# A change to a kernel

A Trainium2 kernel in raw Bass. Each change is traced through the code before it is run; then its result is given, and at the end why.

## The inputs

From the reference program:

~~~python
D_MODEL = 1024
BATCH = 1
SEQ = 512
DEPTH = 1
GRID_W = 64
CTX_LEN = 256
MIX_W = D_MODEL
NA_HEADS = 8
NA_HEAD_DIM = 64
NA_W = NA_HEADS * NA_HEAD_DIM
NA_KH = 8
NA_KW = 16
SGU_GROUPS = 8
SGU_W = MIX_W - NA_W
SGU_GROUP_DIM = SGU_W // SGU_GROUPS
SGU_CHUNK = 128
IN_COLS = 3 * NA_W + 2 * SGU_W
N_GROUPS = 4
EXPERTS_PER_GROUP = 4
N_EXPERTS = N_GROUPS * EXPERTS_PER_GROUP
TOP_K = 2
D_EXPERT = D_MODEL // 2
N_MOD = 6
EPS = 1e-6
DEPTH_2 = 2
D_MIX = D_MODEL
D_CONV = D_MIX // 4
D_LRU = D_MIX // 4
D_ATTN = D_MIX // 2
CONV_KERNEL = 31
LRU_HEADS = 4
LRU_HEAD_DIM = D_LRU // LRU_HEADS
LRU_CONV = 4
LRU_C = 8.0
HEAD_DIM = 64
N_Q_HEADS = D_ATTN // HEAD_DIM
N_KV_HEADS = 2
GQA_REP = N_Q_HEADS // N_KV_HEADS
KV_DIM = N_KV_HEADS * HEAD_DIM
WINDOW = 128
BLOCK = 128
REL_BUCKETS = 32
REL_MAX_DIST = 128
D_FF = 2816
ALPHA = (2.0 * DEPTH_2) ** 0.25
BETA = (8.0 * DEPTH_2) ** -0.25
LN_EPS = 1e-5
D_IN = 2 * D_CONV + 2 * D_LRU + D_ATTN + 2 * KV_DIM
def setup_inputs(seed=0):
    out = dict(first_inputs(seed))
    for name, value in second_inputs(seed + 1).items():
        if name != "x":
            out[name + "_2"] = value
    return out
def setup_inputs(seed=0):
    import zlib
    import numpy as np
    out = dict(_drawn_inputs(seed))
    spreads = {}
    factors = {'q_gain': 8.0,
     'k_gain': 8.0,
     'rpb': 8.0,
     'sgu_ln': 200.0,
     'sgu_b': 200.0,
     'out_gain': 16.587,
     'rg_b': 200.0,
     're_b': 200.0,
     'conv_dw_b_2': 8.0,
     'conv_ln_g_2': 3.138,
     'conv_ln_b_2': 8.0,
     'lru_conv_b_2': 3.857,
     'lru_ba_2': 64.0,
     'lru_bx_2': 31.638,
     'attn_sinks_2': 23.436,
     'rg_w': 2.889,
     're_w': 3.533,
     'w1': 2.746,
     'rel_bias_2': 2.782}
    for name, (base, spread) in spreads.items():
        noise = np.random.default_rng([zlib.crc32(name.encode()), seed]).standard_normal(out[name].shape)
        drawn = base * np.exp(spread * noise) if base else spread * noise
        out[name] = __import__('jax').numpy.asarray(drawn.astype(out[name].dtype))
    for name, factor in factors.items():
        out[name] = (out[name] * factor).astype(out[name].dtype)
    return out
~~~

## The kernel

This version passes the check below. Parts that the changes do not touch are left out, as marked.

~~~python
import concourse.bass as bass
from concourse import mybir
from contextlib import ExitStack
import numpy as np
import math
f32 = mybir.dt.float32
f32r = mybir.dt.float32r
ALU = mybir.AluOpType
ACT = mybir.ActivationFunctionType
AX = mybir.AxisListType
ds = bass.ds
P = 128
SEQ = 512
D = 1024
KC = D // P
TB = SEQ // P
HALF = 512
LAYERS = 2
D_FF = 2816
FC = D_FF // P
# ... lines 21 to 23 left out
N_DOWN = FC
# ... lines 25 to 29 left out
CONV_K = 31
LRU_K = 4
LRU_C = 8.0
QH = 8
BAND = 2 * P
NEG = -1e30
REL_BUCKETS = 32
REL_MAX_DIST = 128
DIST = 3 * P
# ... lines 39 to 45 left out
RP = 2 * GRID - 1
NDR = 15
# ... lines 48 to 52 left out
GROUPS, EPG, EXPERTS = 4, 4, 16
D_EXP = 512
MAX_BLOCKS = 23
# ... lines 56 to 60 left out
        self.at, self.pairs, self.slot = at, pairs, at % 2
# ... lines 62 to 67 left out
        self.nc, self.A, self.PS = nc, A, PS
        self.rows = nc.dram_tensor("dist_rows", [QH, P, DIST], f32, kind="Internal").ap()
# ... lines 70 to 72 left out
        self.loaded, self.widened, self.product, self.ready, self.stored = [sem("dist_" + n) for n in ("loaded", "widened", "product", "ready", "stored")]
# ... lines 74 to 94 left out
def shared(nc, ctx):
    S = Shared()
    sb = lambda n, shape, dt=f32: ctx.enter_context(nc.sbuf_tensor(n, shape, dt))
    sem = lambda n: ctx.enter_context(nc.semaphore(n))
    S.xtok = sb("xtok", [P, TB, D])
    S.xT_hi = sb("xT_hi", [P, KC, SEQ], f32r)
    S.xT_lo = sb("xT_lo", [P, KC, SEQ], f32r)
    S.raw = sb("w_raw", [P, 4, D])
    S.whi = sb("w_part_hi", [P, 2, D], f32r)
    S.wlo = sb("w_part_lo", [P, 2, D], f32r)
    S.ident = sb("identity", [P, P])
    S.PS = ctx.enter_context(nc.psum_tensor("PS", [P, 8, 512], f32))
    S.w_loaded = [sem("w_loaded0"), sem("w_loaded1")]
    S.w_hi, S.w_lo, S.w_used = sem("w_hi_ready"), sem("w_lo_ready"), sem("w_used")
    return S
def first_block(nc, ctx0, S, A, stop=None):
    xtok, xT_hi, xT_lo, raw, whi, wlo, ident, PS = S.xtok, S.xT_hi, S.xT_lo, S.raw, S.whi, S.wlo, S.ident, S.PS
    w_loaded, w_hi, w_lo, w_used = S.w_loaded, S.w_hi, S.w_lo, S.w_used
    ctx = ctx0.enter_context(ExitStack())
# ... lines 114 to 117 left out
    def sb(c, n, shape, dt=f32):
        return c.enter_context(nc.sbuf_tensor(n, shape, dt))
    def load_tile(sp, t, src):
        if t.plus(-1) > 0:
            sp.wait_ge(w_lo, t.plus(-1))
        sp.dma_start(raw[:, t.slot, :].rearrange("p (a n) -> p a n", n=src.shape[-1]), src).then_inc(w_loaded[t.slot], 16)
    def split_hi(t):
        nc.scalar.wait_ge(w_loaded[t.slot], t.loads())
        if t.plus(-1) > 0:
            nc.scalar.wait_ge(w_used, t.plus(-1))
        nc.scalar.activation(whi[:, t.slot, :], raw[:, t.slot, :], ACT.Copy).then_inc(w_hi, 1)
    def split_lo(t):
        nc.vector.wait_ge(w_hi, t.plus(1))
        nc.vector.tensor_tensor(wlo[:, t.slot, :], raw[:, t.slot, :], whi[:, t.slot, :].bitcast(f32), ALU.subtract).then_inc(w_lo, 1)
    def product(out, a, a_at, b, b_at, first, last):
        nc.tensor.matmul(out, a[0][a_at], b[0][b_at], start=first, stop=False)
        nc.tensor.matmul(out, a[0][a_at], b[1][b_at], start=False, stop=False)
        return nc.tensor.matmul(out, a[1][a_at], b[0][b_at], start=False, stop=last)
    W = (whi, wlo)
    XT = (xT_hi, xT_lo)
# ... lines 138 to 144 left out
    ys = nc.dram_tensor("expert_rows", [MAX_BLOCKS * P, D], f32, kind="Internal").ap()
    xs_rows = nc.dram_tensor("slot_rows", [(MAX_BLOCKS + 1) * P, D], f32, kind="Internal").ap()
# ... lines 147 to 187 left out
        def _(pool):
            nc.gpsimd.memset(sc4[:, :, 2:4], 0.0)
            nc.gpsimd.memset(eps6[:, :], EPS)
            pool.drain().then_inc(s_rps, 1)
        @block.scalar
        def _(act):
            def rows_out(n):
                act.wait_ge(a_used, KC * (n + 1) - WHOLE)
                nc.scalar.activation(five_rows[0:4, n, :], PS[0:4, rows_bank[n]:rows_bank[n] + 2, :].rearrange("p a n -> p (a n)"), ACT.Copy).then_inc(s_rows, 1)
# ... lines 197 to 292 left out
    hsum = sb(proj, "head_sums", [P, 3, TB * 8])
# ... lines 294 to 302 left out
        kc, of_ctx = i % KC, i // KC
# ... lines 304 to 307 left out
        src, b, s, (hi, _), full = chunk(i)
# ... lines 309 to 314 left out
        nc.scalar.activation(hi, src, ACT.Identity, bias=b, scale=s).then_inc(hi1, 1)
    def modulate_dve(dve, i):
        src, b, s, (hi, lo), full = chunk(i)
# ... lines 318 to 337 left out
        first = 4 * ((n // 4 + 1) % 2) + (2 if n >= 20 else 0)
# ... lines 339 to 582 left out
    S.distance_rows = DistanceRows(nc, raw, sem, A, PS)
# ... lines 584 to 597 left out
        half, kp = n // 4, MERGE_ROWS[n % 4]
# ... lines 599 to 805 left out
        def _(pool):
            nc.gpsimd.memset(sqb[:, 0:2, :], 0.0).then_inc(s_z2, 1)
            pool.wait_ge(s_z2, 1)
            pool.dma_start(xs_rows.rearrange("(j p) d -> p j d", p=P),
                           sqb[:, 0:2, :].rearrange("p a n -> p (a n)").unsqueeze(1).to_broadcast([P, MAX_BLOCKS + 1, D])).then_inc(s_xsz, 16)
            pool.wait_ge(s_xsz, 16)
        @block.sync
        def _(sp):
            for n in range(2, 8):
                w_out_tile(sp, n)
            for k, row in enumerate((1, 0)):
                sp.wait_ge(w_lo, N_WIN + 7 + k)
                sp.dma_start(raw[:, k, :], late_rows[row, :].partition_broadcast(P)).then_inc(s_late_in, 16)
            sp.wait_ge(s_late_in, 32)
# ... lines 820 to 894 left out
            def transposes(i):
                kc = MERGE_ORDER[i]
                src = ug if kc >= 4 else ona
                for b in range(TB):
                    to = PS[:, 4 + i % 4, b * P:(b + 1) * P] if kc >= 4 else PS[:, 4 + i % 4, :].rearrange("p (r b c) -> p b r c", b=TB, r=NB_ROWS)[:, b]
                    last = nc.tensor.transpose(to, src[:, b, (kc % 4) * P:(kc % 4 + 1) * P], ident[:, :])
                last.then_inc(tr5, 1)
# ... lines 902 to 930 left out
    moe = ExitStack()
    hf = sb(moe, "h_ffn", [P, TB, D])
    slots = sb(moe, "slots", [P, 2, TB])
    slot_i = sb(moe, "slot_index", [P, 2, TB], mybir.dt.int32)
    gates = sb(moe, "gates", [P, 2, TB])
    gf_row = sb(moe, "gf_row", [P, D])
    plan = sb(moe, "plan", [P, 32], mybir.dt.int32)
    RAW, PART, FIRST, NT = 12, 6, 8, 12
    raw_more = sb(moe, "expert_w_raw", [P, RAW - 4, D])
# ... lines 940 to 946 stand in the diff
    def load_down(sp, s, e, k):
        src = A["w2"][0, e, k * P:(k + 1) * P, :].rearrange("a (k p) n -> p (a k) n", p=P)
        sp.dma_start(e_raw(s).rearrange("p (a n) -> p a n", n=D), src).then_inc(e_ld[s % RAW], 16)
    xs_tok = sb(moe, "slot_tokens", [P, D])
# ... lines 951 to 957 stand in the diff
        sem("ex_" + n) for n in ("hi", "lo", "used", "rows_scattered", "rows_loaded", "rows_tr", "rows_hi", "rows_lo", "silu", "hid", "tr",
                                 "hT_hi", "hT_lo", "y", "store", "all_stored")]
    e_half, e_half_hi, e_half_lo = [sem("ex_first_half_" + n) for n in ("tr", "hi", "lo")]
    class At:
        def __init__(self, j, n, back=0, turns=None):
# ... lines 963 to 966 left out
            done = n + 1 if self.first else FIRST + n + 1
# ... lines 968 to 970 left out
    def tail(engine):
        near, last = [engine.value_load(plan[0:1, at:at + 1], min_val=EXPERTS - 2, max_val=MAX_BLOCKS) for at in (26, 25)]
        return lambda n: At(None, n, turns=near), lambda n: At(None, n, turns=last), last
    def wait_lo(engine, t):
        engine.wait_ge(e_lo, t.done)
    def expert_lo(t):
        nc.vector.wait_ge(e_hi, t.done)
        nc.vector.tensor_tensor(e_wlo(t.slot), e_raw(t.slot), e_whi(t.slot).bitcast(f32), ALU.subtract).then_inc(e_lo, 1)
    def scatter(i):
        k, b = i // TB, i % TB
        nc.gpsimd.indirect_dma_start(out=xs_rows[:, :], out_offset=bass.IndirectOffsetOnAxis(ap=slot_i[:, k, b:b + 1], axis=0), in_=hf[:, b, :], in_offset=None).then_inc(e_sc, 16)
# ... lines 982 to 989 left out
    lower = sb(rt, "before", [P, P])
# ... lines 991 to 1008 left out
    with nc.Block() as block:
        @block.sync
        def _(sp):
            for d, n in ((rw[:, :, :], "router_w"), (lower[:, :], "before"), (first4[:, :], "first4"), (jrow[:, :], "jrow")):
# ... lines 1013 to 1025 stand in the diff
            nc.gpsimd.memset(ones[:, :], 1.0)
            nc.gpsimd.memset(unit16[:, :], 1.0)
# ... lines 1028 to 1033 left out
        def _(act):
            def expert_hi(n):
                t = At(0, n)
                act.wait_ge(e_ld[t.slot % RAW], t.loads)
                nc.scalar.activation(e_whi(t.slot), e_raw(t.slot), ACT.Copy).then_inc(e_hi, 1)
            for kc in range(0, KC, 2):
                act.wait_ge(q_tr, kc + 1)
                nc.scalar.activation(hfT[:, kc, :], PS[:, kc, :], ACT.Copy).then_inc(q_ev, 1)
# ... lines 1042 to 1086 left out
        def _(dve):
# ... lines 1088 to 1204 left out
            TT(gates[:, 1, :], gates[:, 0, :], r1[:, 2, :], ALU.mult)
            for n in range(2, 4):
                expert_lo(At(0, n))
            dve.wait_ge(gf_loaded, 16)
# ... lines 1209 to 1427 stand in the diff
UP_HEAD = 4
TAIL = 8
FFN_TILES, FFN_USES = 66, 82
DOWN_SECOND = [0, 1, 2, 3, 6, 7, 4, 5]
# ... lines 1432 to 1434 left out
CUT = SEQ // 2
class Part:
    def __init__(self, n, hi, lo, used, free, first=0, turns=0):
        self.n, self.hi, self.lo = n, hi, lo
        self.made = n + 1 + 4 * turns
        self.room = n - 3 + 4 * turns
        self.loads = 16 * (n // 4 + 1) + 16 * turns
        self.used, self.first = used + 4 * turns, first
        self.free = free + 4 * turns if free else None
def second_block(nc, ctx, S, A, out):
    xtok, xT_hi, xT_lo, ident, PS = S.xtok, S.xT_hi, S.xT_lo, S.ident, S.PS
    whi, wlo = S.whi, S.wlo
    def sem(n):
        return ctx.enter_context(nc.semaphore(n))
    def sb(c, n, shape, dt=f32):
        return c.enter_context(nc.sbuf_tensor(n, shape, dt))
    flat = lambda t: t.rearrange("p a n -> p (a n)")
    raw = [S.raw[:, k, :] for k in range(4)]
    w_loaded = [sem(f"w2_loaded{k}") for k in range(4)]
    w_hi, w_lo, w_used = sem("w2_hi_ready"), sem("w2_lo_ready"), sem("w2_used")
    def load_tile(sp, t, src):
        if t.n >= 4:
            sp.wait_ge(w_lo, t.room)
        sp.dma_start(raw[t.n % 4].rearrange("p (a n) -> p a n", n=src.shape[-1]), src).then_inc(w_loaded[t.n % 4], 16)
    def split_hi(t):
        nc.scalar.wait_ge(w_loaded[t.n % 4], t.loads)
        if t.free is not None:
            nc.scalar.wait_ge(w_used, t.free)
        nc.scalar.activation(t.hi, raw[t.n % 4], ACT.Copy).then_inc(w_hi, 1)
    def split_lo(t):
        nc.vector.wait_ge(w_hi, t.made)
        nc.vector.tensor_tensor(t.lo, raw[t.n % 4], t.hi.bitcast(f32), ALU.subtract).then_inc(w_lo, 1)
    def product(out, a, a_at, b, b_at, first, last):
        nc.tensor.matmul(out, a[0][a_at], b[0][b_at], start=first, stop=False, skip_group_check=True)
        nc.tensor.matmul(out, a[0][a_at], b[1][b_at], start=False, stop=False, skip_group_check=True)
        return nc.tensor.matmul(out, a[1][a_at], b[0][b_at], start=False, stop=last, skip_group_check=True)
    XT = (xT_hi, xT_lo)
    ln_var, ln_rstd, ln_done = [sem("ln_" + n) for n in ("var_ready", "rstd_ready", "rows_normalised")]
    tr_done, xT_hi_ready, xT_ready = sem("rows_turned"), sem("xT_hi_ready"), sem("xT_ready")
    rows_loaded = sem("rows_loaded")
    FIRST = [0, 66, 88, 154, 220, 242]
# ... lines 1476 to 1483 left out
    def ffn_tile(s, k, h=None, tail=None, turns=0):
# ... lines 1485 to 1493 left out
        first, used = u + k + 9, u + 52 + N_DOWN + DOWN_SECOND.index(place) + 1
# ... lines 1495 to 1514 left out
    def up_src(l, j, g, i):
        w = (A["ffn_w_gate_2"], A["ffn_w_up_2"])[g]
        return w[l, j, :, ds(i * P, P)].rearrange("(k p) n -> p k n", p=P)
    def down_src(l, j, n):
        half, kp = n // (FC // 2), n % (FC // 2)
# ... lines 1520 to 1526 left out
        half, kp = n // 4, MOUT_ORDER[n % 4]
        return A["w_out_2"][l, kp * 2 * P:(kp + 1) * 2 * P, half * HALF:(half + 1) * HALF].rearrange("(k p) n -> p k n", p=P)
    class Unplaced:
        def __init__(self, n):
            self.n, self.room = n, n - 3
# ... lines 1532 to 1566 left out
    def ln_finish_dve(dve, s, half, rows_done=None):
# ... lines 1568 to 1580 left out
    def turned(half, kc):
        return PS[:, 4 + kc % 4, kc // 4 * CUT:(kc // 4 + 1) * CUT], slice(half * CUT, (half + 1) * CUT)
# ... lines 1583 to 1590 stand in the diff
            last.then_inc(tr_done, 1)
    def turn_act(act, s, half, kc):
        src, cols = turned(half, kc)
        n = (2 * s + half) * KC
        act.wait_ge(tr_done, n + min(2 * kc + 2, KC))
        if kc >= 4:
            act.wait_ge(xT_ready, n + kc - 3)
        nc.scalar.activation(xT_hi[:, kc, cols], src, ACT.Copy).then_inc(xT_hi_ready, 1)
    def turn_dve(dve, s, half, kc):
        src, cols = turned(half, kc)
        n = (2 * s + half) * KC
        dve.wait_ge(xT_hi_ready, n + kc + 1)
        nc.vector.tensor_tensor(xT_lo[:, kc, cols], src, xT_hi[:, kc, cols].bitcast(f32), ALU.subtract).then_inc(xT_ready, 1)
    F = {n: sem(f"ffn_{n}") for n in ("silu_done", "sum_done", "h_hi_ready", "h_ready")}
# ... lines 1605 to 1655 stand in the diff
    meanvar = sb(ctx, "ln_meanvar", [P, TB, 2])
    rstd = sb(ctx, "ln_rstd", [P, TB])
    eps = sb(ctx, "ln_eps", [P, 1])
    sinks = sb(ctx, "sinks", [P, QH])
    ones_ch = sb(ctx, "ones_channels", [P, P])
    def ffn(s):
# ... lines 1662 to 1664 left out
        with ExitStack() as c:
            h_hi = sb(c, f"h_hi{s}", [P, FC, SEQ], f32r)
            h_lo = sb(c, f"h_lo{s}", [P, FC, SEQ], f32r)
            silu = sb(c, f"silu{s}", [P, 2, SEQ])
            hsum = sb(c, f"hsum{s}", [P, 2, SEQ])
            H = (h_hi, h_lo)
# ... lines 1671 to 1676 stand in the diff
                    whole = q >= 2 * UP_HEAD
# ... lines 1678 to 1685 left out
                    self.done = q0 + q + 1 + 2 * turns
            with nc.Block() as block:
# ... lines 1688 to 1698 stand in the diff
                    with sp.Fori(0, (FC - UP_HEAD) // 2) as ii:
                        for k in range(4):
                            load_tile(sp, T(2 * UP_HEAD + k, ii), up_src(l, j, k % 2, ii * 2 + UP_HEAD + k // 2))
# ... lines 1702 to 1704 left out
                    if final:
                        rows = out[0].rearrange("(b p) d -> p b d", p=P)
                        for b in range(TB):
                            sp.wait_ge(rows_final, b + 1)
                            sp.dma_start(rows[:, b, :], xtok[:, b, :]).then_inc(stored, 16)
                        sp.wait_ge(stored, 16 * TB)
                @block.scalar
                def _(act):
                    def unit(w):
                        act.wait_ge(w_used, w.gate)
                        if w.q >= 2:
                            act.wait_ge(f["sum_done"], w.done - 2)
# ... lines 1717 to 1725 stand in the diff
                        ln_root_act(act, s - 1, 1)
                        split_hi(T(3))
                    unit(Unit(0))
# ... lines 1729 to 1759 left out
                def _(dve):
                    V = nc.vector
                    def unit(w):
                        dve.wait_ge(f["silu_done"], w.done)
                        dve.wait_ge(w_used, w.up)
# ... lines 1765 to 1773 stand in the diff
                        split_lo(T(3))
                        ln_finish_dve(dve, s - 1, 1)
                    unit(Unit(0))
# ... lines 1777 to 1819 left out
                def _(pe):
                    def unit(w, half=None):
                        for g, t in enumerate(w.tiles):
                            pe.wait_ge(w_lo, t.made)
                            if w.q >= 2:
                                pe.wait_ge(f["sum_done"], w.done - 2)
                            elif w.q == 1 and s:
                                pe.wait_ge(ln_var, 2 * s)
                            for kc in range(KC):
                                if half is not None and g == 0:
# ... lines 1830 to 1840 stand in the diff
                    unit(Unit(4), 1)
                    for q in range(5, 8):
                        unit(Unit(q))
# ... lines 1844 to 1846 left out
                    def down(n, blocks, last_of_second=False):
                        half, kp = n // (FC // 2), n % (FC // 2)
                        t = T(N_UP + n)
                        pe.wait_ge(w_lo, t.made)
# ... lines 1851 to 1857 left out
                        last.then_inc(w_used, 1)
# ... lines 1859 to 1862 left out
                    for n in range(N_DOWN - TAIL, N_DOWN):
                        down(n, (0, 1))
                    for at, place in enumerate(DOWN_SECOND):
# ... lines 1866 to 1871 stand in the diff
        "probs_out", "scores_read", "ptr_done", "pt_out0", "pt_out1", "tanh_out", "table_in", "gated_in", "q_lo", "v_turned", "diags", "glu_whole", "taps_done", "conv_ready", "mult_sq", "mult_out", "o_done", "o_out", "otr_done", "half0_read", "chain_a", "chain_b")}
    def mixer(s):
# ... lines 1874 to 1877 left out
        with ExitStack() as c:
# ... lines 1879 to 2170 left out
                def _(sp):
                    for n in range(4):
                        load_tile(sp, Unplaced(TO(0).n + n), mout_src(l, n))
                @block.gpsimd
                def _(pool):
                    nc.gpsimd.tensor_tensor(xc[:, :, :], xc[:, :, :], i_g[:, :, :], ALU.mult).then_inc(m["gated_in"], 1)
# ... lines 2177 to 2321 left out
            with nc.Block() as block:
                @block.sync
                def _(sp):
                    for n in range(4, N_MOUT):
                        load_tile(sp, TO(n), mout_src(l, n))
                    ahead.load(sp)
# ... lines 2328 to 2382 left out
                def _(pe):
# ... lines 2384 to 2387 left out
                    def out_rows(n, blocks, start, stop):
# ... lines 2389 to 2401 left out
                        last.then_inc(w_used, 1)
# ... lines 2403 to 2409 left out
                    transposes(pe, s + 1, 0)
# ... lines 2411 to 2417 stand in the diff
            ffn(s)
# ... lines 2419 to 2447 left out
    rows = np.full((8, NDR, RP + 1), NEG, np.float32)
    rows[:, :, GRID - KW:GRID + KW - 1] = g("rpb")[0]
    qr, qc, kr, kc = np.ogrid[0:NB_ROWS, 0:QCOLS, 0:NB_ROWS, 0:WCOLS]
# ... lines 2451 to 2465 left out
    rows = [g("conv_dw_w_2")] + [g(n)[:, None] for n in ("conv_dw_b_2", "conv_ln_g_2", "conv_ln_b_2")] + [g("lru_conv_w_2")] + [
        g(n)[:, None] for n in ("lru_conv_b_2", "lru_ba_2", "lru_bx_2", "lru_lambda_2")]
# ... lines 2468 to 2472 left out
        S = shared(nc, ctx)
# ... lines 2474 to 2486 left out
~~~

## The check

Each version is built for the chip and then run in the instruction-level simulator with its race detector on. The run must end, and the outputs must be finite and agree with the reference within bounds. A version can fail by a data race, a semaphore race, a deadlock, NaN or inf, wrong values, a read of memory that it has not written, or a refusal by the build. The simulator fills memory that was never written with NaN and refuses most reads of bytes that still belong to an earlier tile. The race detector takes semaphore waits and drains, with what follows from them, as order. Queue order serves between TensorE's matmuls and transposes, except in the row-tile case below; on another engine it does not order a compute instruction's write after an earlier compute instruction's read, whatever the distance. It also counts as data races, when nothing orders them, two engines on one PSUM bank and 32-partition quadrant, reads included; two matmuls from different row tiles of one tiling mode into one bank and quadrant; and two Pool instructions in which different Q7 cores both read or both write the same 16 partitions, the cores being counted from each operand's start partition. A wait on an engine's compute instruction covers its earlier compute instructions. Most reads of SBUF or PSUM bytes last written under another tensor's name are refused, padding included.

## Change 1, to the kernel above

~~~diff
--- before.py
+++ after.py
@@ -940,7 +940,9 @@
     e_ld = [sem(f"ex_loaded{k}") for k in range(RAW)]
     def e_raw(s):
         s %= RAW
-        return raw_more[:, s, :] if s < RAW - 4 else raw[:, (s - RAW + 6) % 4, :]
+        if 4 <= s < 8:
+            return raw[:, (s - 2) % 4, :]
+        return raw_more[:, s if s < 4 else s - 4, :]
     def load_up(sp, s, e, n):
         src = A["w1" if n < 4 else "w3"][0, e, n % 4 * 2 * P:(n % 4 + 1) * 2 * P, :].rearrange("a (p k) n -> p (a k) n", p=P)
         sp.dma_start(e_raw(s).rearrange("p (a n) -> p a n", n=D_EXP), src).then_inc(e_ld[s % RAW], 16)
@@ -951,7 +953,7 @@
     flat_hi, flat_lo = (t[:, :, :].rearrange("p k n -> p (k n)").rearrange("p (s n) -> p s n", n=D) for t in (xT_hi, xT_lo))
     def part(flat, more, s):
         s %= PART
-        return flat[:, s, :] if s < 4 else more[:, s - 4, :]
+        return more[:, s, :] if s < 2 else flat[:, s - 2, :]
     e_whi = lambda s: part(flat_hi, whi, s)
     e_wlo = lambda s: part(flat_lo, wlo, s)
     e_hi, e_lo, e_used, e_sc, e_xs, e_xt, e_xh, e_xl, e_sl, e_hd, e_tr, e_hh, e_hl, e_y, e_st, e_all = [
@@ -1013,13 +1015,13 @@
                 sp.dma_start(d, A[n]).then_inc(q_ld, 16)
             sp.dma_start(rbT[0:4, :], A["rg_b"][0].unsqueeze(1)).then_inc(q_ld, 16)
             sp.dma_start(rbT[4:20, :], A["re_b"][0].rearrange("g e -> (g e)").unsqueeze(1)).then_inc(q_ld, 16)
-            for n in range(FIRST):
+            for n in range(FIRST - 2):
                 load_up(sp, n, slice(0, 1), n)
-            for n in range(RAW - FIRST - 2):
+            for n in range(RAW - FIRST):
                 load_up(sp, FIRST + n, slice(1, 2), n)
             sp.wait_ge(q_n, TB)
-            for n in range(RAW - FIRST - 2, RAW - FIRST):
-                load_up(sp, FIRST + n, slice(1, 2), n)
+            for n in range(FIRST - 2, FIRST):
+                load_up(sp, n, slice(0, 1), n)
             sp.dma_start(gf_row[:, :], late_rows[2, :].partition_broadcast(P)).then_inc(gf_loaded, 16)
         @block.gpsimd
         def _(pool):
@@ -1209,219 +1211,220 @@
     rt.close()
     ex = ExitStack()
     KE = D_EXP // P
+    yb = sb(ex, "y_buf", [P, D])
     xs_hi = sb(ex, "rows_T_hi", [P, KC, P], f32r)
     xs_lo = sb(ex, "rows_T_lo", [P, KC, P], f32r)
     sl = sb(ex, "silu_e", [P, D_EXP])
     hid = sb(ex, "hidden_e", [P, D_EXP])
     hT_hi = sb(ex, "hidden_T_hi", [P, KE, P], f32r)
     hT_lo = sb(ex, "hidden_T_lo", [P, KE, P], f32r)
-    yb = sb(ex, "y_buf", [P, D])
     XS, HT = (xs_hi, xs_lo), (hT_hi, hT_lo)
-    with nc.Block() as block:
-        @block.sync
-        def _(sp):
-            def rows(j):
-                sp.dma_start(xs_tok[:, :], xs_rows[ds(j * P, P), :]).then_inc(e_xs, 16)
-            for n in range(RAW - FIRST, FIRST):
-                wait_lo(sp, At(0, n - RAW + FIRST))
-                load_up(sp, FIRST + n, slice(1, 2), n)
-            n_blocks = sp.value_load(plan[0:1, 24:25], min_val=EXPERTS, max_val=MAX_BLOCKS)
-            Near, Last, before_last = tail(sp)
-            sp.wait_ge(e_xt, 1)
-            sp.wait_ge(e_sc, 16 * 2 * TB)
-            rows(1)
+    def experts_sp(sp, first_tile):
+        def rows(j):
+            sp.dma_start(xs_tok[:, :], xs_rows[ds(j * P, P), :]).then_inc(e_xs, 16)
+        for n in range(RAW - FIRST, FIRST):
+            wait_lo(sp, At(0, n - RAW + FIRST))
+            load_up(sp, FIRST + n, slice(1, 2), n)
+        n_blocks = sp.value_load(plan[0:1, 24:25], min_val=EXPERTS, max_val=MAX_BLOCKS)
+        Near, Last, before_last = tail(sp)
+        sp.wait_ge(e_xt, 1)
+        sp.wait_ge(e_sc, 16 * 2 * TB)
+        rows(1)
+        for k in range(4):
+            wait_lo(sp, At(0, k + 4))
+            load_down(sp, FIRST + 8 + k, slice(0, 1), k)
+        with sp.Fori(2, n_blocks) as j:
+            e = sp.value_load(plan[0:1, ds(j, 1)], min_val=0, max_val=EXPERTS - 1)
+            for n in range(8):
+                wait_lo(sp, At(j, n, 1))
+                load_up(sp, FIRST + n, ds(e, 1), n)
+                if n == 3:
+                    sp.wait_ge(e_xt, j)
+                    rows(j)
+            e = sp.value_load(plan[0:1, ds(j - 1, 1)], min_val=0, max_val=EXPERTS - 1)
             for k in range(4):
-                wait_lo(sp, At(0, k + 4))
-                load_down(sp, FIRST + 8 + k, slice(0, 1), k)
-            with sp.Fori(2, n_blocks) as j:
-                e = sp.value_load(plan[0:1, ds(j, 1)], min_val=0, max_val=EXPERTS - 1)
-                for n in range(8):
-                    wait_lo(sp, At(j, n, 1))
-                    load_up(sp, FIRST + n, ds(e, 1), n)
-                    if n == 3:
-                        sp.wait_ge(e_xt, j)
-                        rows(j)
-                e = sp.value_load(plan[0:1, ds(j - 1, 1)], min_val=0, max_val=EXPERTS - 1)
-                for k in range(4):
-                    wait_lo(sp, At(j, 8 + k, 1))
-                    load_down(sp, FIRST + 8 + k, ds(e, 1), k)
-            sp.wait_ge(e_xt, n_blocks)
-            rows(n_blocks)
-            e = sp.value_load(plan[0:1, ds(n_blocks - 1, 1)], min_val=0, max_val=EXPERTS - 1)
-            for k in range(4):
-                wait_lo(sp, Near(k))
-                load_down(sp, FIRST + k, ds(e, 1), k)
-        @block.gpsimd
-        def _(pool):
-            for i in range(5, 2 * TB):
-                scatter(i)
-            pool.wait_ge(e_all, 1)
-        @block.tensor
-        def _(pe):
-            def rows_T(n, more):
-                if more:
-                    pe.wait_ge(e_xs, 16 * n - 16)
-                for kc in range(KC):
-                    if kc == KC // 2 and not more:
-                        last.then_inc(e_half, 1)
-                    last = nc.tensor.transpose(PS[:, kc // 4, (kc % 4) * P:(kc % 4 + 1) * P], xs_tok[:, kc // 2 * 2 * P:(kc // 2 + 1) * 2 * P].rearrange("t (p k) -> t k p", k=2)[:, kc % 2, :], ident[:, :])
-                last.then_inc(e_xt, 1)
-            def up(t):
-                n = t.n
-                wait_lo(pe, t)
-                for kk in range(2):
-                    kc = n % 4 * 2 + kk
-                    last = product(PS[:, 2 + n // 4, :], XS, (slice(None), kc), (e_whi(t.slot), e_wlo(t.slot)), (slice(None), slice(kk * D_EXP, (kk + 1) * D_EXP)), kc == 0, kc == KC - 1)
-                last.then_inc(e_used, 1)
-            def down(t, k):
-                wait_lo(pe, t)
-                for h in range(2):
-                    last = product(PS[:, 6 + h, :], HT, (slice(None), k), (e_whi(t.slot), e_wlo(t.slot)), (slice(None), slice(h * HALF, (h + 1) * HALF)), k == 0, k == KE - 1)
-                last.then_inc(e_used, 1)
-            def hidden_T(n):
-                for k in range(KE):
-                    last = nc.tensor.transpose(PS[:, 4, k * P:(k + 1) * P], hid[:, k * P:(k + 1) * P], ident[:, :])
-                last.then_inc(e_tr, 1)
-            rows_T(1, False)
-            n_blocks = pe.value_load(plan[0:1, 24:25], min_val=EXPERTS, max_val=MAX_BLOCKS)
-            Near, Last, before_last = tail(pe)
-            for n in range(FIRST):
-                if n in (0, 2):
-                    pe.wait_ge(*((e_half_lo, 1) if n == 0 else (e_xl, 1)))
-                up(At(0, n))
+                wait_lo(sp, At(j, 8 + k, 1))
+                load_down(sp, FIRST + 8 + k, ds(e, 1), k)
+        sp.wait_ge(e_xt, n_blocks)
+        rows(n_blocks)
+        e = sp.value_load(plan[0:1, ds(n_blocks - 1, 1)], min_val=0, max_val=EXPERTS - 1)
+        for k in range(4):
+            wait_lo(sp, Near(k))
+            load_down(sp, FIRST + k, ds(e, 1), k)
+        for k in range(4):
+            wait_lo(sp, Near(8 + (k + 2) % 4))
+            first_tile(k)
+    def experts_pool(pool):
+        for i in range(5, 2 * TB):
+            scatter(i)
+        pool.wait_ge(e_all, 1)
+    def experts_pe(pe):
+        def rows_T(n, more):
+            if more:
+                pe.wait_ge(e_xs, 16 * n - 16)
+            for kc in range(KC):
+                if kc == KC // 2 and not more:
+                    last.then_inc(e_half, 1)
+                last = nc.tensor.transpose(PS[:, kc // 4, (kc % 4) * P:(kc % 4 + 1) * P], xs_tok[:, kc // 2 * 2 * P:(kc // 2 + 1) * 2 * P].rearrange("t (p k) -> t k p", k=2)[:, kc % 2, :], ident[:, :])
+            last.then_inc(e_xt, 1)
+        def up(t):
+            n = t.n
+            wait_lo(pe, t)
+            for kk in range(2):
+                kc = n % 4 * 2 + kk
+                last = product(PS[:, 2 + n // 4, :], XS, (slice(None), kc), (e_whi(t.slot), e_wlo(t.slot)), (slice(None), slice(kk * D_EXP, (kk + 1) * D_EXP)), kc == 0, kc == KC - 1)
+            last.then_inc(e_used, 1)
+        def down(t, k):
+            wait_lo(pe, t)
+            for h in range(2):
+                last = product(PS[:, 6 + h, :], HT, (slice(None), k), (e_whi(t.slot), e_wlo(t.slot)), (slice(None), slice(h * HALF, (h + 1) * HALF)), k == 0, k == KE - 1)
+            last.then_inc(e_used, 1)
+        def hidden_T(n):
+            for k in range(KE):
+                last = nc.tensor.transpose(PS[:, 4, k * P:(k + 1) * P], hid[:, k * P:(k + 1) * P], ident[:, :])
+            last.then_inc(e_tr, 1)
+        rows_T(1, False)
+        n_blocks = pe.value_load(plan[0:1, 24:25], min_val=EXPERTS, max_val=MAX_BLOCKS)
+        Near, Last, before_last = tail(pe)
+        for n in range(FIRST):
+            if n in (0, 2):
+                pe.wait_ge(*((e_half_lo, 1) if n == 0 else (e_xl, 1)))
+            up(At(0, n))
+            if n == 5:
+                rows_T(2, True)
+        with pe.Fori(1, n_blocks) as j:
+            pe.wait_ge(e_hd, j + 1)
+            pe.wait_ge(e_xl, j + 1)
+            for n in range(8):
+                up(At(j, n))
+                if n == 0:
+                    hidden_T(j)
                 if n == 5:
-                    rows_T(2, True)
-            with pe.Fori(1, n_blocks) as j:
-                pe.wait_ge(e_hd, j + 1)
-                pe.wait_ge(e_xl, j + 1)
-                for n in range(8):
-                    up(At(j, n))
-                    if n == 0:
-                        hidden_T(j)
-                    if n == 5:
-                        rows_T(j + 2, True)
-                pe.wait_ge(e_hl, j)
-                pe.wait_ge(e_y, j)
-                for k in range(KE):
-                    down(At(j, 8 + k), k)
-            pe.wait_ge(e_hd, n_blocks + 1)
-            hidden_T(n_blocks)
-            pe.wait_ge(e_hl, n_blocks)
-            pe.wait_ge(e_y, n_blocks)
+                    rows_T(j + 2, True)
+            pe.wait_ge(e_hl, j)
+            pe.wait_ge(e_y, j)
             for k in range(KE):
-                down(Last(k), k)
-        @block.scalar
-        def _(act):
-            def send(n):
-                act.wait_ge(e_y, n + 1)
-                act.dma_start(ys[ds(n * P - P, P), :], yb[:, :]).then_inc(e_st, 16)
-            def hi(t):
-                act.wait_ge(e_ld[t.slot % RAW], t.loads)
-                if not (t.first and t.n < PART):
-                    act.wait_ge(e_used, t.free)
-                nc.scalar.activation(e_whi(t.slot), e_raw(t.slot), ACT.Copy).then_inc(e_hi, 1)
-            def rows_hi(n):
-                act.wait_ge(e_xt, n)
-                nc.scalar.activation(xs_hi[:, :, :].rearrange("p k n -> p (k n)"), PS[:, 0:2, :].rearrange("p a n -> p (a n)"), ACT.Copy).then_inc(e_xh, 1)
-            def hidden_hi(n):
-                act.wait_ge(e_tr, n)
-                nc.scalar.activation(hT_hi[:, :, :].rearrange("p k n -> p (k n)"), PS[:, 4, :], ACT.Copy).then_inc(e_hh, 1)
-            def silu(n, t):
-                act.wait_ge(e_used, t.done)
-                act.wait_ge(e_hd, n)
-                nc.scalar.activation(sl[:, :], PS[:, 2, :], ACT.Silu).then_inc(e_sl, 1)
-            for h in range(2):
-                act.wait_ge(*((e_half, 1) if h == 0 else (e_xt, 1)))
-                nc.scalar.activation(xs_hi[:, 4 * h:4 * h + 4, :].rearrange("p k n -> p (k n)"), PS[:, h, :], ACT.Copy).then_inc(e_xh if h else e_half_hi, 1)
-            n_blocks = act.value_load(plan[0:1, 24:25], min_val=EXPERTS, max_val=MAX_BLOCKS)
-            Near, Last, before_last = tail(act)
-            for n in range(PART, FIRST):
-                hi(At(0, n))
-            def turn(j, first):
-                hi(At(j, 0))
-                hi(At(j, 1))
-                if first:
-                    silu(1, At(0, 3))
-                    for n in range(2, 5):
-                        hi(At(j, n))
-                act.wait_ge(e_used, At(j, 7, 1).done)
-                rows_hi(j + 1)
-                for n in range(5 if first else 2, 7):
+                down(At(j, 8 + k), k)
+        pe.wait_ge(e_hd, n_blocks + 1)
+        hidden_T(n_blocks)
+        pe.wait_ge(e_hl, n_blocks)
+        pe.wait_ge(e_y, n_blocks)
+        for k in range(KE):
+            down(Last(k), k)
+    def experts_act(act, first_tiles):
+        def send(n):
+            act.wait_ge(e_y, n + 1)
+            act.dma_start(ys[ds(n * P - P, P), :], yb[:, :]).then_inc(e_st, 16)
+        def hi(t):
+            act.wait_ge(e_ld[t.slot % RAW], t.loads)
+            if not (t.first and t.n < PART):
+                act.wait_ge(e_used, t.free)
+            nc.scalar.activation(e_whi(t.slot), e_raw(t.slot), ACT.Copy).then_inc(e_hi, 1)
+        def rows_hi(n):
+            act.wait_ge(e_xt, n)
+            nc.scalar.activation(xs_hi[:, :, :].rearrange("p k n -> p (k n)"), PS[:, 0:2, :].rearrange("p a n -> p (a n)"), ACT.Copy).then_inc(e_xh, 1)
+        def hidden_hi(n):
+            act.wait_ge(e_tr, n)
+            nc.scalar.activation(hT_hi[:, :, :].rearrange("p k n -> p (k n)"), PS[:, 4, :], ACT.Copy).then_inc(e_hh, 1)
+        def silu(n, t):
+            act.wait_ge(e_used, t.done)
+            act.wait_ge(e_hd, n)
+            nc.scalar.activation(sl[:, :], PS[:, 2, :], ACT.Silu).then_inc(e_sl, 1)
+        for h in range(2):
+            act.wait_ge(*((e_half, 1) if h == 0 else (e_xt, 1)))
+            nc.scalar.activation(xs_hi[:, 4 * h:4 * h + 4, :].rearrange("p k n -> p (k n)"), PS[:, h, :], ACT.Copy).then_inc(e_xh if h else e_half_hi, 1)
+        n_blocks = act.value_load(plan[0:1, 24:25], min_val=EXPERTS, max_val=MAX_BLOCKS)
+        Near, Last, before_last = tail(act)
+        for n in range(PART, FIRST):
+            hi(At(0, n))
+        def turn(j, first):
+            hi(At(j, 0))
+            hi(At(j, 1))
+            if first:
+                silu(1, At(0, 3))
+                for n in range(2, 5):
                     hi(At(j, n))
-                hidden_hi(j)
-                for n in range(7, 10):
-                    hi(At(j, n))
-                if not first:
-                    send(j - 1)
-                silu(j + 1, At(j, 3))
-                hi(At(j, 10))
-                hi(At(j, 11))
-            turn(1, True)
-            with act.Fori(2, n_blocks) as j:
-                turn(j, False)
-            for k in range(4):
-                hi(Last(k))
-            hidden_hi(n_blocks)
-            send(before_last)
-            send(n_blocks)
-            act.wait_ge(e_st, 16 * n_blocks + 16)
-            act.sem_inc(e_all, 1)
-        @block.vector
-        def _(dve):
-            V = nc.vector
-            lo = expert_lo
-            def rows_lo(n):
-                dve.wait_ge(e_xh, n)
-                V.tensor_tensor(xs_lo[:, :, :].rearrange("p k n -> p (k n)"), PS[:, 0:2, :].rearrange("p a n -> p (a n)"), xs_hi[:, :, :].rearrange("p k n -> p (k n)").bitcast(f32), ALU.subtract).then_inc(e_xl, 1)
-            def hidden(n, t):
-                dve.wait_ge(e_sl, n)
-                dve.wait_ge(e_used, t.done)
-                V.tensor_tensor(hid[:, :], sl[:, :], PS[:, 3, :], ALU.mult).then_inc(e_hd, 1)
-            def hidden_lo(n):
-                dve.wait_ge(e_hh, n)
-                V.tensor_tensor(hT_lo[:, :, :].rearrange("p k n -> p (k n)"), PS[:, 4, :], hT_hi[:, :, :].rearrange("p k n -> p (k n)").bitcast(f32), ALU.subtract).then_inc(e_hl, 1)
-            def rows_out(n, done):
-                dve.wait_ge(e_used, done)
-                dve.wait_ge(e_st, 16 * n)
-                V.tensor_tensor(yb[:, :], PS[:, 6:8, :].rearrange("p a n -> p (a n)"), gf_row[:, :], ALU.mult).then_inc(e_y, 1)
-            V.sem_inc(e_st, 16)
-            V.sem_inc(e_y, 1)
-            V.sem_inc(e_hd, 1)
-            for h in range(2):
-                dve.wait_ge(*((e_half_hi, 1) if h == 0 else (e_xh, 1)))
-                V.tensor_tensor(xs_lo[:, 4 * h:4 * h + 4, :].rearrange("p k n -> p (k n)"), PS[:, h, :], xs_hi[:, 4 * h:4 * h + 4, :].rearrange("p k n -> p (k n)").bitcast(f32), ALU.subtract).then_inc(e_xl if h else e_half_lo, 1)
-            for n in range(4, FIRST):
-                lo(At(0, n))
-            n_blocks = dve.value_load(plan[0:1, 24:25], min_val=EXPERTS, max_val=MAX_BLOCKS)
-            Near, Last, before_last = tail(dve)
-            def turn(j, first):
-                for n in range(5 if first else 2):
-                    lo(At(j, n))
-                hidden(j, At(j, 7, 1))
-                rows_lo(j + 1)
-                for n in range(5 if first else 2, 7):
-                    lo(At(j, n))
-                hidden_lo(j)
-                if not first:
-                    rows_out(j - 1, At(j, 11, 1).done)
-                for n in range(7, 12):
-                    lo(At(j, n))
-            turn(1, True)
-            with dve.Fori(2, n_blocks) as j:
-                turn(j, False)
-            lo(Last(0))
-            lo(Last(1))
-            hidden(n_blocks, Near(7))
-            rows_out(before_last, Near(11).done)
-            hidden_lo(n_blocks)
-            lo(Last(2))
-            lo(Last(3))
-            rows_out(n_blocks, Last(3).done)
-    ex.close()
-    S.ys, S.slot_i, S.gates, S.y_rows = ys, slot_i, gates, raw_more
+            act.wait_ge(e_used, At(j, 7, 1).done)
+            rows_hi(j + 1)
+            for n in range(5 if first else 2, 7):
+                hi(At(j, n))
+            hidden_hi(j)
+            for n in range(7, 10):
+                hi(At(j, n))
+            if not first:
+                send(j - 1)
+            silu(j + 1, At(j, 3))
+            hi(At(j, 10))
+            hi(At(j, 11))
+        turn(1, True)
+        with act.Fori(2, n_blocks) as j:
+            turn(j, False)
+        for k in range(4):
+            hi(Last(k))
+        hidden_hi(n_blocks)
+        send(before_last)
+        act.wait_ge(e_used, Near(11).done)
+        first_tiles()
+        send(n_blocks)
+        act.wait_ge(e_st, 16 * n_blocks + 16)
+        act.sem_inc(e_all, 1)
+    def experts_dve(dve, first_tiles):
+        V = nc.vector
+        lo = expert_lo
+        def rows_lo(n):
+            dve.wait_ge(e_xh, n)
+            V.tensor_tensor(xs_lo[:, :, :].rearrange("p k n -> p (k n)"), PS[:, 0:2, :].rearrange("p a n -> p (a n)"), xs_hi[:, :, :].rearrange("p k n -> p (k n)").bitcast(f32), ALU.subtract).then_inc(e_xl, 1)
+        def hidden(n, t):
+            dve.wait_ge(e_sl, n)
+            dve.wait_ge(e_used, t.done)
+            V.tensor_tensor(hid[:, :], sl[:, :], PS[:, 3, :], ALU.mult).then_inc(e_hd, 1)
+        def hidden_lo(n):
+            dve.wait_ge(e_hh, n)
+            V.tensor_tensor(hT_lo[:, :, :].rearrange("p k n -> p (k n)"), PS[:, 4, :], hT_hi[:, :, :].rearrange("p k n -> p (k n)").bitcast(f32), ALU.subtract).then_inc(e_hl, 1)
+        def rows_out(n, done):
+            dve.wait_ge(e_used, done)
+            dve.wait_ge(e_st, 16 * n)
+            V.tensor_tensor(yb[:, :], PS[:, 6:8, :].rearrange("p a n -> p (a n)"), gf_row[:, :], ALU.mult).then_inc(e_y, 1)
+        V.sem_inc(e_st, 16)
+        V.sem_inc(e_y, 1)
+        V.sem_inc(e_hd, 1)
+        for h in range(2):
+            dve.wait_ge(*((e_half_hi, 1) if h == 0 else (e_xh, 1)))
+            V.tensor_tensor(xs_lo[:, 4 * h:4 * h + 4, :].rearrange("p k n -> p (k n)"), PS[:, h, :], xs_hi[:, 4 * h:4 * h + 4, :].rearrange("p k n -> p (k n)").bitcast(f32), ALU.subtract).then_inc(e_xl if h else e_half_lo, 1)
+        for n in range(4, FIRST):
+            lo(At(0, n))
+        n_blocks = dve.value_load(plan[0:1, 24:25], min_val=EXPERTS, max_val=MAX_BLOCKS)
+        Near, Last, before_last = tail(dve)
+        def turn(j, first):
+            for n in range(5 if first else 2):
+                lo(At(j, n))
+            hidden(j, At(j, 7, 1))
+            rows_lo(j + 1)
+            for n in range(5 if first else 2, 7):
+                lo(At(j, n))
+            hidden_lo(j)
+            if not first:
+                rows_out(j - 1, At(j, 11, 1).done)
+            for n in range(7, 12):
+                lo(At(j, n))
+        turn(1, True)
+        with dve.Fori(2, n_blocks) as j:
+            turn(j, False)
+        lo(Last(0))
+        lo(Last(1))
+        hidden(n_blocks, Near(7))
+        rows_out(before_last, Near(11).done)
+        hidden_lo(n_blocks)
+        lo(Last(2))
+        lo(Last(3))
+        dve.wait_ge(e_used, Near(11).done)
+        first_tiles()
+        rows_out(n_blocks, Last(3).done)
+    S.ys, S.slot_i, S.gates = ys, slot_i, gates
+    S.experts_sp, S.experts_pool, S.experts_pe, S.experts_act, S.experts_dve = experts_sp, experts_pool, experts_pe, experts_act, experts_dve
+    for memory in (ex, moe, ctx):
+        memory.close()
     def finish():
-        moe.close()
-        ctx.close()
         nc.clear_and_free_semaphores(own_sems)
         nc.all_engine_barrier()
     S.finish_first = finish
@@ -1583,8 +1586,8 @@
     def transposes(pe, s, half):
         if s:
             pe.wait_ge(ln_done, 2 * (s - 1) + half + 1)
-        elif half == 0:
-            pe.wait_ge(rows_in, 2)
+        else:
+            pe.wait_ge(rows_in, 2 * half + 2)
         for kc in (0, 4, 1, 5, 2, 6, 3, 7):
             for i in range(2):
                 last = nc.tensor.transpose(turned(half, kc)[0][:, i * P:(i + 1) * P], xtok[:, 2 * half + i, kc * P:(kc + 1) * P], ident[:, :])
@@ -1605,51 +1608,6 @@
     rows_final, stored = sem("rows_final"), sem("stored")
     y_in = [sem(f"y_rows{b}") for b in range(TB)]
     rows_in, consts_set = sem("rows_added"), sem("constants_set")
-    with nc.Block() as block:
-        @block.sync
-        def _(sp):
-            for k in range(4):
-                load_tile(sp, Unplaced(k), up_src(0, 0, k % 2, k // 2))
-        @block.gpsimd
-        def _(pool):
-            for b in range(TB):
-                for k in range(2):
-                    nc.gpsimd.indirect_dma_start(out=S.y_rows[:, 2 * b + k, :], out_offset=None, in_=S.ys[:, :], in_offset=bass.IndirectOffsetOnAxis(ap=S.slot_i[:, k, b:b + 1], axis=0)).then_inc(y_in[b], 16)
-        @block.scalar
-        def _(act):
-            for k in range(2):
-                split_hi(ffn_tile(0, k))
-            for kc in range(KC):
-                turn_act(act, 0, 0, kc)
-        @block.vector
-        def _(dve):
-            def added(b):
-                dve.wait_ge(y_in[b], 32)
-                for k in range(2):
-                    last = nc.vector.scalar_tensor_tensor(xtok[:, b, :], S.y_rows[:, 2 * b + k, :], S.gates[:, k, b:b + 1], xtok[:, b, :], ALU.mult, ALU.add)
-                    if k == 0:
-                        dve.drain()
-                last.then_inc(rows_in, 1)
-            for k in range(2):
-                split_lo(ffn_tile(0, k))
-            added(0)
-            added(1)
-            for kc in range(KC):
-                turn_dve(dve, 0, 0, kc)
-            added(2)
-            added(3)
-        @block.tensor
-        def _(pe):
-            transposes(pe, 0, 0)
-            for k in range(2):
-                t = ffn_tile(0, k)
-                pe.wait_ge(w_lo, t.made)
-                for kc in range(KC):
-                    if k == 0:
-                        pe.wait_ge(xT_ready, kc + 1)
-                    last = product(PS[:, k, 0:CUT], (t.hi, t.lo), (slice(None), slice(kc * P, (kc + 1) * P)), XT, (slice(None), kc, slice(0, CUT)), kc == 0, kc == KC - 1)
-                last.then_inc(w_used, 1)
-    S.finish_first()
     g_row = sb(ctx, "ln_g_row", [P, D])
     b_row = sb(ctx, "ln_b_row", [P, D])
     stats = sb(ctx, "ln_stats", [P, TB, 2, 6])
@@ -1671,6 +1629,8 @@
             tail_hi = sb(c, f"tail_hi{s}", [P, 2, D], f32r)
             tail_lo = sb(c, f"tail_lo{s}", [P, 2, D], f32r)
             T = lambda k, turns=0: ffn_tile(s, k, H, (tail_hi, tail_lo), turns)
+            y_rows = [flat(t).bitcast(f32) for t in (h_lo[:, FC - 4:FC - 2, :], h_lo[:, FC - 2:, :])] + [flat(silu[:, :, :]), flat(hsum[:, :, :])] + [
+                t[:, k, :].bitcast(f32) for t in (tail_hi, tail_lo) for k in range(2)]
             class Unit:
                 def __init__(self, q, turns=0):
                     self.q, self.turns = q, turns
@@ -1688,11 +1648,17 @@
                 @block.gpsimd
                 def _(pool):
                     if s == 0:
+                        S.experts_pool(pool)
+                        for b in range(TB):
+                            for k in range(2):
+                                nc.gpsimd.indirect_dma_start(out=y_rows[2 * b + k], out_offset=None, in_=S.ys[:, :], in_offset=bass.IndirectOffsetOnAxis(ap=S.slot_i[:, k, b:b + 1], axis=0)).then_inc(y_in[b], 16)
                         nc.gpsimd.memset(eps[:, :], LN_EPS)
                         nc.gpsimd.memset(ones_ch[:, :], 1.0 / 256.0)
                         pool.drain().then_inc(consts_set, 1)
                 @block.sync
                 def _(sp):
+                    if s == 0:
+                        S.experts_sp(sp, lambda k: load_tile(sp, Unplaced(k), up_src(0, 0, k % 2, k // 2)))
                     for k in range(4, 8):
                         load_tile(sp, T(k), up_src(l, j, k % 2, k // 2))
                     norm_rows(sp, s)
@@ -1717,9 +1683,13 @@
                         nc.scalar.activation(silu[:, w.two, 0:w.width], PS[:, 2 * w.two, 0:w.width], ACT.Silu).then_inc(f["silu_done"], 1)
                         act.wait_ge(f["sum_done"], w.done)
                         nc.scalar.activation(h_hi[:, ds(w.i, 1), w.cols], hsum[:, w.two:w.two + 1, 0:w.width], ACT.Copy).then_inc(f["h_hi_ready"], 1)
+                    def first_tiles():
+                        for k in range(4):
+                            split_hi(T(k))
                     if s == 0:
-                        split_hi(T(2))
-                        split_hi(T(3))
+                        S.experts_act(act, first_tiles)
+                        for kc in range(KC):
+                            turn_act(act, 0, 0, kc)
                         act.wait_ge(consts_set, 1)
                     else:
                         split_hi(T(2))
@@ -1765,9 +1735,26 @@
                         V.scalar_tensor_tensor(hsum[:, w.two, 0:w.width], silu[:, w.two, 0:w.width], 0.5, PS[:, 2 * w.two + 1, 0:w.width], ALU.mult, ALU.mult).then_inc(f["sum_done"], 1)
                         dve.wait_ge(f["h_hi_ready"], w.done)
                         V.tensor_tensor(h_lo[:, ds(w.i, 1), w.cols], hsum[:, w.two:w.two + 1, 0:w.width], h_hi[:, ds(w.i, 1), w.cols].bitcast(f32), ALU.subtract).then_inc(f["h_ready"], 1)
+                    def first_tiles():
+                        for k in range(2):
+                            split_lo(T(k))
+                    def added(b):
+                        dve.wait_ge(y_in[b], 32)
+                        for k in range(2):
+                            last = V.scalar_tensor_tensor(xtok[:, b, :], y_rows[2 * b + k], S.gates[:, k, b:b + 1], xtok[:, b, :], ALU.mult, ALU.add)
+                            if k == 0:
+                                dve.drain()
+                        last.then_inc(rows_in, 1)
                     if s == 0:
+                        S.experts_dve(dve, first_tiles)
                         split_lo(T(2))
                         split_lo(T(3))
+                        added(0)
+                        added(1)
+                        for kc in range(KC):
+                            turn_dve(dve, 0, 0, kc)
+                        added(2)
+                        added(3)
                     else:
                         ln_sums_dve(dve, 1)
                         split_lo(T(2))
@@ -1830,11 +1817,11 @@
                                     pe.wait_ge(xT_ready, (2 * s + half) * KC + kc + 1)
                                 last = product(PS[:, 2 * w.two + g, 0:w.width], (t.hi, t.lo), (slice(None), slice(kc * P, (kc + 1) * P)), XT, (slice(None), kc, w.cols), kc == 0, kc == KC - 1)
                             last.then_inc(w_used, 1)
-                    if s:
-                        unit(Unit(0), 0)
+                    if s == 0:
+                        S.experts_pe(pe)
+                        transposes(pe, 0, 0)
+                    unit(Unit(0), 0)
                     unit(Unit(1))
-                    if s == 0:
-                        pe.wait_ge(xT_ready, KC)
                     transposes(pe, s, 1)
                     unit(Unit(2))
                     unit(Unit(3))
@@ -1866,6 +1853,8 @@
                         if at == 4 and not final:
                             transposes(pe, s + 1, 0)
                         down(N_DOWN - TAIL + place, (2, 3), at == TAIL - 1)
+    ffn(0)
+    S.finish_first()
     M = {n: sem(f"mix_{n}") for n in (
         "pads_set", "small_loaded", "gates_loaded", "gates_done", "gates_out", "scan_out",
         "mean_done", "sq_done", "var_done", "std_out", "norm_out", "silu_out", "evac", "y_hi", "y_ready", "scores_done", "max_out", "rows_mixed", "taps_read", "vt_out",
@@ -2411,7 +2400,7 @@
                     for n in (4, 5):
                         out_rows(n, (2, 3), None, 5)
             room.close()
-    for s in range(6):
+    for s in range(1, 6):
         if s in MIXERS:
             mixer(s)
         else:
~~~

### Trace

1. The diff in order.
- `e_raw`: slots 4..7 map to `raw`, the rest to `raw_more`.
- `part`: slots 0,1 map to `whi`/`wlo`, 2..5 to `xT_hi`/`xT_lo`.
- Router block loads: tiles 0..5 and 8..11 early, 6 and 7 after `q_n`.
- Expert block: becomes five functions, `yb` moves to the front of `ex`, and four first tiles of the second block are loaded and split at its end.
- `ex`, `moe` and `ctx` close before those functions are traced. `finish` keeps only the semaphore clear and barrier.
- `transposes`: `rows_in` wait is 2 or 4.
- The small block before the FFN is gone. Gathers, `added` and turns move into `ffn(0)`, with `y_rows` laid over `h_lo`, `silu`, `hsum`, `tail_hi`, `tail_lo`.
- PE: experts, transposes, then `unit(Unit(0), 0)`; the `xT_ready, KC` wait goes.
- `ffn(0)` and `finish_first` come before `M`; the loop starts at 1.

2. `e_raw` with RAW=12: 0..3 give raw_more 0..3; 4,5,6,7 give raw 2,3,0,1; 8..11 give raw_more 4..7. All twelve are distinct. Late rows lie in raw 0 and 1. The old code held tiles 10 and 11 (raw 0,1) behind `q_n`; the new code holds 6 and 7, again raw 0,1. Raw 2 and 3 were filled early before too. Each slot has its own `e_ld`, so the order of issue disturbs no count.

3. `part`: `whi` has two rows, the flat view four, giving six distinct places. The router block splits tiles 0 and 1 into `whi` now, tiles that formerly went to the flat view. Both arrays hold operands of matmuls from earlier Blocks; the printed router lines use `hfT`, `rw` and `lower` instead. Nothing printed conflicts.

4. Does loading the first FFN tile overwrite a live raw row? Blocks start at tile 8+12(j-1). Near(8..11) have slots 16..19, mod 12 = 4..7, thus raw 2,3,0,1. For k=0 the wait is Near(10), raw 0; k=1 Near(11), raw 1; k=2 Near(8), raw 2; k=3 Near(9), raw 3. Last(0..3) have slots 8..11, raw_more 4..7. `e_lo` follows `e_hi`, so both readers are done. Exact match.

5. Are `whi`/`wlo` free for T(0) and T(1)? The last expert tiles have slots mod 6 = 2,3,4,5, the flat view. Slots 0 and 1 belong last to Near(10) and Near(11). ACT and DVE both wait `e_used, Near(11).done` before `first_tiles`. Closed.

6. Deadlock at the joint? SP needs `e_lo` to Near(11), already produced by `lo` in the last turn. ACT runs hi(Last 0..3), `hidden_hi`, `send(before_last)`, then four `split_hi`. DVE runs `rows_out(before_last)` first, which feeds that send; then `hidden_lo`, lo(Last 2,3), then split_lo(T(0)) on `w_hi` 1. PE's down needs only lo(Last 3) and `e_y`. ACT's `send(nb)` needs `rows_out(nb)`, which needs PE. A cycle would need `t.free` of T(2) or T(3) to be a count of `w_used`. Those parts are in left-out lines. With FIRST[0]=0 no earlier use exists in this FFN, and in the removed block two uses had passed. This is not settled by print, but nothing shown gives them a wait.

7. Overlap of freed and new memory. From the released base the second block takes `g_row` and `b_row` (8192 bytes), small ones under 1 KiB, h_hi 45056, h_lo 45056, silu 4096, hsum 4096, tails 16384. The old side holds X bytes of `ctx` tensors (left out), hf 16384, small ones, gf_row 4096, plan, raw_more 32768, xs_tok 4096, and the `ex` tensors 20480. The gates and `slot_i` lie more than 16 KiB above the base, above `g_row`/`b_row`/`eps`.
`norm_rows` writes low bytes after SP has waited `e_sc` for all eight scatters, so reads of `hf` are over. The Pool memsets follow `e_all`.

8. Gathers: `pool.wait_ge(e_all, 1)` comes after ACT's wait for `16 * n_blocks + 16` on `e_st`, with one 16 from DVE, so every store has landed. They write each of eight rows of 1024 fp32: h_lo rows FC-4..FC-1 make two, silu one, hsum one, tails four. `added(b)` waits 32 on `y_in[b]`, two full increments. The bytes are read under the names that wrote them.

9. Do `silu`, `hsum` or the gates get overwritten early? ACT's silu of Unit(0) follows PE Unit(0), which follows `transposes(pe, 0, 0)` on `rows_in` 2, set by `added(1)`, the reader of silu and hsum. DVE's own hsum write waits `silu_done`, giving the same chain. A unit writes `h_hi` only after `sum_done`, and DVE issues that after `added(3)`; hence gates and tails have been read by then. `slot_i` is read by gathers completed before `added(3)`. The unprinted piece is where T(2) and T(3) lie: ACT writes their high parts before `rows_out(nb)` and while `yb`, `gf_row` and raw_more rows may be live. The moved `yb` bears on that layout, and the offset X is not printed, so the overlap cannot be formed.

10. PSUM: experts use 0,1,2,3,4,6,7. Transposes of the FFN write 4..7 after `rows_in` 2, after DVE `rows_out(nb)` and `hidden_lo`, the latter after ACT's `hidden_hi`. Banks 0,1: the unread last `rows_T` and then Unit(0) are both PE. Half 1 rewrites 4..7 only after Unit(0) took `xT_ready` through 8, so the removed wait is covered. `xT_hi` writes follow `tr_done`, after PE's last down.

11. `xtok` rows: the second pair is added after the turns of half 0; `transposes(pe, 0, 1)` waits `rows_in` 4. The two adds have a drain between them.

12. `finish_first` follows the Block of `ffn(0)`, so expert semaphores are cleared after all their waits. Names used by `ffn` printed here (F, y_in, consts) exist before the call; `M` appears in no printed line of it. The tensors live together are no more than before, as `moe` was already closed ahead of the FFN's.

13. Forecast: no printed line breaks. The riskiest access is the split of T(2) and T(3) into memory that may still belong to expert tensors, followed by the gathers into `y_rows`; the latter closes with `pool.wait_ge(e_all, 1)`, the former rests on unprinted placement. Should it fail, a data race there comes first. A pass is likelier.

Verdict before the run: it passes the check (chance of passing: 64 in 100).

### Result

The version passed the check. It also gave the right result on a Trainium2 chip.

## Why change 1 passed

A near version failed with a data race:

~~~text
RaceCondition: Single-core race (core 0)
WRITE(w_raw) without proper synchronization with prior op READ(w_raw) which is DVE instruction #762, but this WRITE is only synchronized with DVE instructions through #760. The current op is SDMA packets on HWDGE queue of SP (qSPDynamicHW) engines 0,1,2,3,4,5,6,7,8,9,10,11,12,13,14,15 (#328 on engine 0).
Prior Instruction I-4495 : DVE TensorTensor wait:S[ex_hi]>=R[DVE_tmp_4492] out=[dt.float32r@w_part_lo_set:[[2048, 128], [1, 1024]]] in=[dt.float32@w_raw_set:[[4096, 128], [1, 1024]], dt.float32@w_part_hi_set:[[2048, 128], [1, 1024]]] op=AluOpType.subtract  update:S[ex_lo]++1
[cut]
~~~

From that version to this one:

~~~diff
--- before.py
+++ after.py
@@ -1253,5 +1253,5 @@
             load_down(sp, FIRST + k, ds(e, 1), k)
         for k in range(4):
-            wait_lo(sp, Near(8 + k))
+            wait_lo(sp, Near(8 + (k + 2) % 4))
             first_tile(k)
     def experts_pool(pool):
~~~

The easiest break is the reload of `raw` while expert splits still read it. `load_tile(sp, Unplaced(k), ...)` has no wait of its own for k = 0 to 3, since it waits only `if t.n >= 4`; its order comes from `experts_sp`. Under the new `e_raw`, Near(8), Near(9), Near(10) and Near(11) have slots 4, 5, 6 and 7 mod 12, which are `raw` rows 2, 3, 0 and 1. First tile k writes row k. `wait_lo(sp, Near(8 + (k + 2) % 4))` therefore waits for Near(10), Near(11), Near(8) and Near(9), each the last expert reader of the row.

The near version waited `Near(8 + k)`. For k = 0 it waited for Near(8) and wrote row 0, which Near(10) reads. The message shows this distance: the write is ordered through DVE #760, the reader is #762. It names `w_raw` and the output `w_part_lo`; Near(10) has slot 0 mod 6, which `part` puts in `wlo`. The pair is likely k = 0 against Near(10), as the message prints no row. k = 1 had the same fault (not run separately); k = 2 and 3 waited for later counts and were covered.

The deciding rule is the check's: a write after another engine's read needs a semaphore wait. `ex_lo`, raised by that subtract, supplies it.

The trace in hindsight. The forecast was right. Step 4 decided it: it matched all four waits to rows 0, 1, 2 and 3, the very line where the near version differs. One word is too strong: step 6 says that PE's down needs `only` lo(Last 3) and `e_y`, but `experts_pe` also waits `e_hd` and, before those tiles, `pe.wait_ge(e_hl, n_blocks)`. DVE issues `hidden(n_blocks, Near(7))` and `hidden_lo(n_blocks)`, which raise these, before its own `first_tiles()`, and ACT issues `hidden_hi(n_blocks)` before its own, so the step's finding on the cycle is unchanged. Step 13 ranked the split of T(2) and T(3) as riskiest, although the near run broke at step 4's place. Step 5 took it as given that T(0) and T(1) lie in `whi`/`wlo`; their placement is left out. Steps 6 and 9 left the `free` counts and the placement of T(2) and T(3) open; the pass shows no deadlock and no reported overlap in this run, and the chip run gave the right result.

To carry over. When a slot-to-row map is rotated and the next phase's loads are pulled in behind the old readers, compute for each load which old tile last reads that row, and compare it with the tile whose count the load waits for.
